# A change to a kernel

A Trainium2 kernel in raw Bass. Each change is traced through the code before it is run; then its result is given, and at the end why.

## The inputs

From the reference program:

~~~python
D_MODEL = 1024
BATCH = 1
SEQ = 256
DEPTH = 1
DEC_BATCH = 8
DEC_SEQ = 8
PAST_LEN = 2048
PAGE_SIZE = 128
D_MIX = D_MODEL
D_CONV = D_MIX // 2
D_HGRN = D_MIX - D_CONV
CONV_WIDTH = 3
CONV_GROUPS = 8
HGRN_EXPAND = 128
HGRN_HEADS = D_HGRN // HGRN_EXPAND
DK = HGRN_EXPAND
DV = D_HGRN // HGRN_HEADS
CHUNK = 64
N_EXPERTS = 32
TOP_K = 4
D_FF = D_MODEL
SWIGLU_LIMIT = 7.0
SWIGLU_ALPHA = 1.702
EPS = 1e-6
D_PROJ = 3 * D_CONV + 4 * D_HGRN
kernel_name = "hybrid_shortconv_hgrn2_moe_step"
_drawn_inputs = setup_inputs
def setup_inputs(seed: int = 0) -> dict:
    key = jax.random.key(seed)
    ks = jax.random.split(key, 24)
    nrm = lambda k, s, sc: jax.random.normal(k, s, jnp.float32) * sc
    return {
        "x_prompt": nrm(ks[0], (BATCH, SEQ, D_MODEL), 1.0),
        "x_sample": nrm(ks[1], (DEC_BATCH, DEC_SEQ, D_MODEL), 1.0),
        "state_conv": nrm(ks[2], (DEPTH, DEC_BATCH, CONV_WIDTH - 1, D_CONV), 1.0),
        "state_hgrn": nrm(ks[3], (DEPTH, DEC_BATCH, HGRN_HEADS, DK, DV), 0.3),
        "lb_logits": nrm(ks[4], (DEPTH + 1, D_HGRN), 0.5),
        "norm_mix_w": 1.0 + nrm(ks[5], (DEPTH, D_MODEL), 0.02),
        "w_in": nrm(ks[6], (DEPTH, D_MODEL, D_PROJ), D_MODEL ** -0.5),
        "conv_w": nrm(ks[7], (DEPTH, CONV_WIDTH, D_CONV), CONV_WIDTH ** -0.5),
        "conv_b": nrm(ks[8], (DEPTH, D_CONV), 0.01),
        "gnorm_w": 1.0 + nrm(ks[9], (DEPTH, D_HGRN), 0.02),
        "w_out": nrm(ks[10], (DEPTH, D_MIX, D_MODEL), D_MIX ** -0.5),
        "norm_ffn_w": 1.0 + nrm(ks[11], (DEPTH, D_MODEL), 0.02),
        "router_w": nrm(ks[12], (DEPTH, D_MODEL, N_EXPERTS), D_MODEL ** -0.5),
        "router_b": nrm(ks[13], (DEPTH, N_EXPERTS), 0.01),
        "w_gate": nrm(ks[14], (DEPTH, N_EXPERTS, D_MODEL, D_FF), D_MODEL ** -0.5),
        "b_gate": nrm(ks[15], (DEPTH, N_EXPERTS, D_FF), 0.01),
        "w_up": nrm(ks[16], (DEPTH, N_EXPERTS, D_MODEL, D_FF), D_MODEL ** -0.5),
        "b_up": nrm(ks[17], (DEPTH, N_EXPERTS, D_FF), 0.01),
        "w_down": nrm(ks[18], (DEPTH, N_EXPERTS, D_FF, D_MODEL), D_FF ** -0.5),
        "b_down": nrm(ks[19], (DEPTH, N_EXPERTS, D_MODEL), 0.01),
        "final_norm_w": 1.0 + nrm(ks[20], (D_MODEL,), 0.02),
    }
def setup_inputs(seed=0):
    import zlib
    import numpy as np
    out = dict(_drawn_inputs(seed))
    spreads = {}
    factors = {'b_gate': 8.0, 'b_up': 22.028, 'b_down': 8.0, 'final_norm_w': 8.622}
    for name, (base, spread) in spreads.items():
        noise = np.random.default_rng([zlib.crc32(name.encode()), seed]).standard_normal(out[name].shape)
        drawn = base * np.exp(spread * noise) if base else spread * noise
        out[name] = __import__('jax').numpy.asarray(drawn.astype(out[name].dtype))
    for name, factor in factors.items():
        out[name] = (out[name] * factor).astype(out[name].dtype)
    return out
~~~

## The kernel

This version passes the check below. Parts that the changes do not touch are left out, as marked.

~~~python
import concourse.bass as bass
from concourse import mybir
from contextlib import ExitStack
def hybrid_shortconv_hgrn2_moe_step(nc, A):
    f32, bf16, u8 = mybir.dt.float32, mybir.dt.bfloat16, mybir.dt.uint8
    i32, u32 = mybir.dt.int32, mybir.dt.uint32
    ALU, ACT, AX = mybir.AluOpType, mybir.ActivationFunctionType, mybir.AxisListType
    D = 1024
    KT = D // 128
    NP, NSEQ, LS = 256, 8, 8
    NT = NP + NSEQ * LS
    TOK = [(0, 128), (128, 128), (256, 64)]
    NH = 4
    E = 32
    SLOTS = 64
    ROUNDS = NT // SLOTS
    HALF = D // 2
    WIDE = [D, D, HALF]
    TOPK = 4
    LIMIT, ALPHA, EPS = 7.0, 1.702, 1e-6
# ... lines 21 to 24 left out
    LPE = 12
    MATS = 3 * E
    GROUP_AT = (8, 12, 0, 4, 16)
    NG_ = len(GROUP_AT)
    SLOTS_IN_RING = 4 * NG_
    FIRST = 2
# ... lines 31 to 41 stand in the diff
        special = (L_S0, L_S0 + 1, L_S0 + NR, L_S0 + NR + 1, L_BIAS, L_BIAS + 1)
        return 16 * sum(1 for q in range(L % NR, L + 1, NR) if q not in special)
# ... lines 44 to 60 left out
    LAST = [0, 6, 3]
# ... lines 62 to 66 left out
    with ctx:
        def sb(name, shape, dt=f32):
            return ctx.enter_context(nc.sbuf_tensor(name, shape, dt))
        def sem(name):
            return ctx.enter_context(nc.semaphore(name))
        ring = sb("ring", [128, SLOTS_IN_RING, 2048])
        x = sb("x", [128, 2 * D + HALF])
        R1 = sb("R1", [128, 5120])
        RT = sb("RT", [128, 2560])
        R4 = sb("R4", [128, 2656])
# ... lines 77 to 79 left out
        def view(region, at, pattern=None, **kw):
            n = 1
            for v in kw.pop("shape"):
                n *= v
            ap = region[:, at:at + n]
            return ap.rearrange(pattern, **kw) if pattern else ap
        xb = [x[:, 0:D], x[:, D:2 * D], x[:, 2 * D:2 * D + HALF]]
# ... lines 87 to 92 left out
        yout = view(R1, 0, "p (b d) -> p b d", shape=(3, D), b=3)
        junk2 = view(R1, 3072, shape=(D,))
# ... lines 95 to 106 left out
        h2f = view(RT, 0, "p (b d) -> p b d", shape=(2, D), b=2)
        kTok = view(R3, 1280, "p (n d) -> p n d", shape=(10, 128), n=10)
        stP = view(RT, 0, "p (h d) -> p h d", shape=(4, 128), h=4)
        tailT = view(RT, 512, shape=(512,))
# ... lines 111 to 125 stand in the diff
        roundStart = consts[:, 546:554]
        seqMask = consts[:, 554:562]
        expId = consts[:, 562:594]
        levMask = sb("levMask", [128, NLEV, 128], u8)
        fold = sb("fold", [128, 64])
        fours = sb("fours", [128, E])
        halfIota = sb("halfIota", [128, 4 * SLOTS])
        levMaskS = sc[:, 3, 384:432].bitcast(u8).rearrange("p (l t) -> p l t", l=3)
# ... lines 134 to 143 stand in the diff
        oml = sb("oml", [128, 4])
        epsT = sb("epsT", [128, 1])
        tail = sb("tail", [128, 4, 18])
        st = sb("st", [128, 24])
# ... lines 148 to 151 left out
        ex = sb("ex", [128, 3, 4])
        comb = sb("comb", [128, 3, E + 1])
        sel = sb("sel", [128, 3, E], bf16)
        posm = sb("posm", [128, 3, E + 1])
# ... lines 156 to 162 stand in the diff
        lateIn = [sem(f"late_in{g}") for g in range(NG_)]
        endIn = sem("end_in")
# ... lines 165 to 167 left out
        s0Out, stOut, tailOut, yOut = sem("s0_out"), sem("state_out"), sem("tail_out"), sem("y_out")
        parMM, histMM, xTMM, projMM, levMM, oMM = sem("par_mm"), sem("hist_mm"), sem("xT_mm"), sem("proj_mm"), sem("lev_mm"), sem("o_mm")
# ... lines 170 to 172 left out
        wUsed = sem("w_used")
        xgMM, gtMM, xgTMM, hidTMM, scatMM = sem("xg_mm"), sem("gt_mm"), sem("xgT_mm"), sem("hidT_mm"), sem("scat_mm")
# ... lines 175 to 180 left out
        sigDone, xgOut, gtOut, hidTOut = sem("sig_done"), sem("xg_out"), sem("gt_out"), sem("hidT_out")
        finSq, finRoot = sem("fin_sq"), sem("fin_root")
# ... lines 183 to 186 left out
                                                         sem("sel_done"), sem("pos_out"))
        h2Parts, roundsDone, histOut, epsOut, maskOut = (sem("h2_parts"), sem("rounds_done"), sem("hist_out"), sem("eps_out"),
# ... lines 189 to 196 stand in the diff
        busyOut = sem("busy_out")
        identIn, foldOut, foldMM, finFoldMM, earlyP = sem("ident_in"), sem("fold_out"), sem("fold_mm"), sem("fin_fold_mm"), sem("early_p")
        rwOut = sem("rw_out")
        lgPartMM, lgPartOut = sem("lg_part_mm"), sem("lg_part_out")
        vSelDone, s0Scaled, tailIn, biasDone, biasPart, biasRest, ehDone = (sem("vsel_done"), sem("s0_scaled"), sem("tail_in"),
# ... lines 202 to 215 left out
        START = 1
        def bank(h):
            return 2 + 2 * (h % 2) + h // 2
        def credit(eng, *sems):
            for s in sems:
# ... lines 221 to 229 stand in the diff
                        one_round(r)
                        close_round(r)
# ... lines 232 to 239 stand in the diff
        def _(sp):
            def load_matrix(i, e, m):
                g = i % NG_
                at = GROUP_AT[g]
                sp.dma_start(ring[:, at:at + 4, :].rearrange("p s n -> p (s n)"), w_exp[m][e]).then_inc(groupIn[g], 16)
                sp.sem_inc(lateIn[g], 16)
            def load_half(i, e, m, half):
                g = i % NG_
                at = GROUP_AT[g] + 2 * half
                sp.dma_start(ring[:, at:at + 2, :].rearrange("p s n -> p (s n)"),
                             w_exp[m][e, :, 4 * D * half:4 * D * half + 4 * D]).then_inc((groupIn, lateIn)[half][g], 16)
# ... lines 251 to 269 left out
            sp.dma_start(rw[:], A["router_w"][0].rearrange("(k p) e -> p k e", p=128)).then_inc(routerIn, 16)
            sp.dma_start(rb[:], A["router_b"][0].partition_broadcast(128)).then_inc(routerIn, 16)
            sp.wait_ge(projMM, load_done(L_BIAS + 1 - NR))
            for m in range(3):
                for part in range(4):
                    sp.dma_start(biasRaw[32 * part:32 * part + 32, D * m:D * m + D], b_exp[m]).then_inc(biasIn, 16)
            for c in range(4):
                sp.wait_ge(projMM, load_done(L_WOUT + c - NR))
                sp.dma_start(slot_k(L_WOUT + c, D), w_out[:, 2 * c:2 * c + 2, :]).then_inc(ringIn[(L_WOUT + c) % NR], 16)
# ... lines 279 to 299 stand in the diff
                    load_half(i, e, m, 0)
                    if i == MATS - 1:
                        sp.wait_ge(wUsed, used(3))
                        load_quarter(i, e, m, 2, lateIn[i % NG_])
                        sp.wait_ge(wUsed, used(4))
                        load_quarter(i, e, m, 3, endIn)
                    else:
                        sp.wait_ge(wUsed, used(4))
                        load_half(i, e, m, 1)
# ... lines 309 to 336 stand in the diff
            sp.wait_ge(tailOut, 32)
        @block.gpsimd
        def _(pool):
# ... lines 340 to 346 left out
            for p in range(2):
                pool.tensor_tensor(vSel[p], v[:, 2, 128 * p:128 * p + 128].unsqueeze(1).broadcast_to([128, 4, 128]),
                                   seqMask[:, 0:4].unsqueeze(2).broadcast_to([128, 4, 128]), ALU.mult).then_inc(vSelDone, 1)
# ... lines 350 to 354 left out
            def pick(value, par):
                pool.sem_inc(aloneP, 1)
                pool.tensor_copy(eh[:, par, :], expCol[:, value].broadcast_to([128, SLOTS])).then_inc(ehDone, 1)
            pool.wait_ge(tailIn, 1)
            def one_round(r):
                pool.wait_ge(ehDone, r * (E + 1) + START)
# ... lines 361 to 371 stand in the diff
            further_rounds(pool, one_round)
        @block.scalar
        def _(act):
            credit(act, sigDone, xgOut, gtOut, hidTOut, yHigh, yMid)
            act.dma_start(parRows[:], A["par_rows"]).then_inc(parIn, 16)
            act.dma_start(histRows[0:16, :], A["state_conv"][0].rearrange("b w c -> (b w) c")).then_inc(histIn, 16)
            act.wait_ge(epsOut, 1)
            act.activation(st[:, 22:23], epsT[:], ACT.Sqrt).then_inc(warm, 1)
            for b in range(3):
# ... lines 381 to 384 left out
                if b < 2:
                    act.wait_ge(ssqDone, b + 1)
                    total = st[:, b:b + 1]
# ... lines 388 to 479 left out
            def bring_table(func, n):
                act.wait_ge(warm, n)
                act.activation(st[:, 22:23], epsT[:], func).then_inc(warm, 1)
# ... lines 483 to 499 left out
            act.activation(tailT[0:18, :], ps[0:18, 7, :], ACT.Copy).then_inc(tailTOut, 1)
            act.wait_ge(tailTOut, 1)
            act.dma_start(A["new_conv_prompt"][0, 0], tailT[0:2, :]).then_inc(tailOut, 16)
# ... lines 503 to 559 stand in the diff
            def did(ins, s=step):
                ins.then_inc(s, 1)
                count[s.name] = count.get(s.name, 0) + 1
                return s, count[s.name]
            def need(*done):
# ... lines 565 to 571 stand in the diff
            did(dve.memset(u[:, :, 0:2], 0.0))
            did(dve.memset(comb[:], 0.0))
            did(dve.memset(posm[:], 0.0))
            did(dve.memset(lg[:], 0.0))
            def scale_rows(b):
                dve.wait_ge(rootDone, b + 1)
                need(did(dve.reciprocal(st[:, 6 + b:7 + b], st[:, 3 + b:4 + b])))
                TS(xs[b], xb[b], st[:, 6 + b:7 + b], None, ALU.mult).then_inc(scaleDone, 1)
            LB, CW, CB, GN, NM, NF, NG = 0, 8, 20, 24, 28, 36, 44
            def norm_columns(b):
                t0, n = TOK[b]
# ... lines 583 to 821 left out
            def one_round(r):
                p0, e0 = r * (E + 1), r * E
                def prepare(m, col):
                    dve.wait_ge(xgMM, m + START)
                    dve.wait_ge(gtMM, m + START)
                    for b in range(3):
                        ins = spread(b, col)
                    ins.then_inc(prep, 1)
                def keep_gates(m, col, par):
                    dve.tensor_copy(gates[:, par, :], comb[:, :, col].rearrange("p b o -> p (b o)")).then_inc(gatesDone, 1)
                def gathered(m):
                    dve.wait_ge(xgTMM, m + 1 + START)
                    TT(xgT.rearrange("p (c a s) -> p c a s", c=4, a=2),
# ... lines 835 to 846 stand in the diff
                    dve.wait_ge(yMid, e + START)
                    TT(yrest, ps[:, 2, :], ysb[0], ALU.subtract).then_inc(yRest, 1)
# ... lines 849 to 854 stand in the diff
                else:
                    count_rounds()
                gathered(p0)
                if isinstance(r, int):
                    weigh(0, 3)
                keep_gates(p0, slice(0, 1), buf(0))
                if isinstance(r, int):
# ... lines 862 to 920 stand in the diff
            pe.wait_ge(busyOut, 1)
# ... lines 922 to 928 stand in the diff
                return ins
            for b in range(3):
# ... lines 931 to 934 left out
                if b == 0:
                    pe.wait_ge(ssqDone, 3)
                    pe.wait_ge(foldOut, 1)
                    sum_halves(st[:, 2:3], ps[:, 7, 0:1]).then_inc(foldMM, 1)
# ... lines 939 to 1190 left out
            def one_round(r):
                p0, e0 = r * (E + 1), r * E
                def gather(m):
                    pe.wait_ge(prep, m + 1 + START)
                    pe.wait_ge(xgTOut, m + START)
                    if not isinstance(m, int) or m > 0:
                        gather_block(0)
                        gather_block(1)
                    gather_block(2).then_inc(xgMM, 1)
                def turn_gates(m):
                    pe.wait_ge(roundsDone, 1)
                    pe.wait_ge(prep, m + 1 + START)
                    pe.wait_ge(gtOut, m + START)
                    for b, (t0, n) in enumerate(TOK):
                        ins = MM(ps[:, 5, t0:t0 + n], P[0:n, b, :], identb[0:n, 0:n], start=True, stop=True)
                    ins.then_inc(gtMM, 1)
                def turn(m):
                    pe.wait_ge(xgOut, m + 1 + START)
# ... lines 1209 to 1233 stand in the diff
                    for k in range(KT):
                        if k == 0:
# ... lines 1236 to 1246 stand in the diff
                            if k // 2 < len(between):
                                between[k // 2]()
                def fourth(ap, c):
                    return ap.rearrange("p (q j) -> p j q", j=4)[:, c, :]
                half_c = lambda ap: (lambda k: ap[:, 128 * (k % 4) + 64 * (k // 4):128 * (k % 4) + 64 * (k // 4) + 64])
                gather(p0)
                turn_gates(p0)
                if isinstance(r, int):
                    stay_busy(1)
# ... lines 1256 to 1327 stand in the diff
        ("new_hgrn_sample", (1, 8, 4, 128, 128))]
def _constants():
    import numpy as np
# ... lines 1331 to 1339 left out
    return consts, np.ascontiguousarray(np.stack(lev, axis=1).astype(np.float32))
def kernel(**inputs):
# ... lines 1342 to 1344 left out
    nc = bacc.Bacc("TRN2", target_bir_lowering=False, num_devices=1, dynamic_dma_scratch_size=1024)
# ... lines 1346 to 1353 stand in the diff
    for n, shape in _OUT:
# ... lines 1355 to 1358 left out
~~~

## The check

Each version is built for the chip and then run in the instruction-level simulator with its race detector on. The run must end, and the outputs must be finite and agree with the reference within bounds. A version can fail by a data race, a semaphore race, a deadlock, NaN or inf, wrong values, a read of memory that it has not written, or a refusal by the build. The simulator fills memory that was never written with NaN and refuses most reads of bytes that still belong to an earlier tile.

## Change 1, to the kernel above

~~~diff
--- before.py
+++ after.py
@@ -31,11 +31,17 @@
     PER_LOOP = NG_
     LOOPS = (E - FIRST) // PER_LOOP
     ML = 3 * PER_LOOP
+    I_GATE, I_UP, I_DOWN = [0] + [3 * j - 1 for j in range(1, E)], [1] + [3 * j for j in range(1, E)], [3 * j + 4 for j in range(E - 1)] + [MATS - 1]
+    BEFORE_LOOP = I_GATE[FIRST]
     HALVES_TO, HALVES_FROM = 12, MATS - 12
+    def matrix_of(i):
+        for m, at in enumerate((I_GATE, I_UP, I_DOWN)):
+            if i in at:
+                return at.index(i), m
+    def used_after(at, j):
+        return 4 * (at[j] + 1)
     def buf(j):
-        return (0, 1, 0, 1, 2)[(j - FIRST) % PER_LOOP]
-    def buf_before(j):
-        return buf(j - 1) if j else buf(E - 1)
+        return j % PER_LOOP
     def loads_of(g):
         return len(range(g, MATS, NG_))
     def ring_value(L):
@@ -111,15 +117,19 @@
         x2T = view(R1, 3840, "p (k t) -> p k t", shape=(8, 128), k=8)
         lgPart = view(R1, 4864, shape=(128,))
         ga, gs, gu, xgs, xgT = [view(RT, 512 * n, shape=(512,)) for n in range(5)]
-        hidT, gt, hid, yrest = ga, gs, gu, xgs
+        gt, hid, yrest, yLast = gs, gu, xgs, xgT
+        hidT = view(R1, 3840, shape=(512,))
         ysb = R1[:, 4608:5120].bitcast(bf16).rearrange("p (s d) -> p s d", s=2)
         ysb = [ysb[:, 0, :], ysb[:, 1, :], R4[:, 2400:2656].bitcast(bf16)]
+        gates = view(R4, 1856, "p (n b) -> p n b", shape=(PER_LOOP, 3), n=PER_LOOP)
         cv = view(R4, 0, "p (c t) -> p c t", shape=(4, NT), c=4)
         u = view(R4, 1280, "p (c t) -> p c t", shape=(4, NT + 2 + 2 * NSEQ), c=4)
         junk = view(R4, 0, shape=(D,))
         bias3 = R4[:, 0:1536].bitcast(bf16).rearrange("p (m d) -> p m d", m=3)
         oh = view(R4, 1536, "p (b k e) -> p b k e", shape=(3, TOPK, E), b=3, k=TOPK)
-        PT = R4[:, 1920:2400].bitcast(bf16).rearrange("p (n t) -> p n t", n=3)
+        PT = [R4[:, at:at + NT // 2].bitcast(bf16) for at in (1920, 2080, 2240, 1536, 1696)]
+        fnwAll = ring[:, GROUP_AT[1], :]
+        fnw = [fnwAll[:, 0:D], fnwAll[:, 0:D], fnwAll[:, D:D + HALF]]
         consts = sb("consts", [128, 128 * 4 + 34 + 8 + 8 + 32])
         ident, tri, ones, iota2 = [consts[:, 128 * n:128 * n + 128] for n in range(4)]
         expCol = consts[:, 512:546]
@@ -134,10 +144,9 @@
         trib = sb("trib", [128, 128], bf16)
         onesb = sb("onesb", [128, 128], bf16)
         identb = sb("identb", [128, 128], bf16)
-        gates = sb("gates", [128, 3, 3])
         rw = sb("rw", [128, 8, E])
         rb = sb("rb", [128, E])
-        parRows = sb("parRows", [60, 128])
+        parRows = sb("parRows", [52, 128])
         par = sb("par", [128, 52])
         lbW = sb("lbW", [128, 5, 4])
         lb = sb("lb", [128, 4])
@@ -156,7 +165,8 @@
         cmax = sb("cmax", [128, 1])
         roundsT = sb("rounds", [128, 1], i32)
         P = sb("P", [128, 4, 2 * SLOTS], bf16)
-        eh = sb("eh", [128, 3, SLOTS], bf16)
+        eh = sb("eh", [128, PER_LOOP, SLOTS], bf16)
+        PTLast = sb("PTLast", [128, NT])
         ps = ctx.enter_context(nc.psum_tensor("ps", [128, 8, 512], f32))
         ringIn = [sem(f"ring_in{s}") for s in range(NR)]
         groupIn = [sem(f"group_in{g}") for g in range(NG_)]
@@ -189,8 +199,8 @@
                                                          sem("mask_out"))
         prep, gatesDone, aDone, uDone, tDone = sem("prep"), sem("gates_done"), sem("a_done"), sem("u_done"), sem("t_done")
         hidDone, xgTOut, accDone = sem("hid_done"), sem("xgT_out"), sem("acc_done")
-        posShift, moeDone, finDone, normed = sem("pos_shift"), sem("moe_done"), sem("fin_done"), sem("normed")
-        lastMM, fnwMM = sem("last_mm"), sem("fnw_mm")
+        posShift, finDone, normed = sem("pos_shift"), sem("fin_done"), sem("normed")
+        finScale, fnwIn, ptLastOut = sem("fin_scale"), sem("fnw_in"), sem("pt_last_out")
         yHigh, yRest, yMid, yLow = sem("y_high"), sem("y_rest"), sem("y_mid"), sem("y_low")
         aloneP, aloneV, aloneT = sem("alone_pool"), sem("alone_dve"), sem("alone_pe")
         warm = sem("warm")
@@ -221,9 +231,12 @@
                 eng.sem_inc(s, START)
         def count_of_rounds(eng):
             return eng.value_load(roundsT[0:1, :], min_val=1, max_val=ROUNDS)
-        def further_rounds(eng, one_round, close_round=lambda r: None, rounds=None):
+        def further_rounds(eng, one_round, close_round=lambda r: None, rounds=None, ending=lambda: None):
             rounds = count_of_rounds(eng) if rounds is None else rounds
-            with eng.If(rounds > 1):
+            with eng.If(rounds < 2):
+                ending()
+                eng.nop()
+            with eng.Else():
                 close_round(0)
                 with eng.Fori(1, ROUNDS) as r:
                     with eng.If(rounds > r):
@@ -232,8 +245,7 @@
                         eng.nop()
                     with eng.Else():
                         eng.nop()
-                eng.nop()
-            with eng.Else():
+                ending()
                 eng.nop()
         block = ctx.enter_context(nc.Block())
         @block.sync
@@ -279,21 +291,21 @@
             for i in range(2):
                 for before in range(GROUP_AT[i], GROUP_AT[i] + 4):
                     sp.wait_ge(projMM, load_done(before))
-                load_matrix(i, 0, i)
+                load_matrix(i, *matrix_of(i))
             sp.wait_ge(stSOut, NH)
             sp.dma_start(A["new_hgrn_sample"][0].rearrange("b h k v -> k (b h) v"), s0).then_inc(s0Out, 16)
             sp.wait_ge(mixDone, NH)
             sp.wait_ge(stSMM, 2)
             sp.wait_ge(vSelDone, 2)
-            load_half(4, 1, 1, 0)
+            load_half(4, *matrix_of(4), 0)
             sp.wait_ge(s0Out, 16)
             sp.wait_ge(biasDone, 1)
-            load_matrix(2, 0, 2)
+            load_matrix(2, *matrix_of(2))
             sp.wait_ge(woutMM, 3)
-            load_matrix(3, 1, 0)
-            load_half(4, 1, 1, 1)
+            load_matrix(3, *matrix_of(3))
+            load_half(4, *matrix_of(4), 1)
             for i in range(NG_, MATS):
-                e, m = i // 3, i % 3
+                e, m = matrix_of(i)
                 used = lambda n: 4 * (i - NG_) + n + START
                 if i < HALVES_TO or i >= HALVES_FROM:
                     sp.wait_ge(wUsed, used(2))
@@ -309,28 +321,36 @@
                 else:
                     sp.wait_ge(wUsed, used(4))
                     load_matrix(i, e, m)
-                if i % ML == 3 * FIRST - 1 and 3 * FIRST < i < MATS - 1:
-                    sp.sem_inc(endIn, 16)
             sp.wait_ge(roundsDone, 1)
+            NEXT = MATS - NG_ + 2
             def all_loads(r):
-                for i in range(3 * FIRST):
+                for i in range(BEFORE_LOOP):
                     sp.wait_ge(wUsed, r * (LPE * E) + 4 * max(0, i - NG_ + 1) + START)
-                    load_matrix(i, i // 3, i % 3)
+                    load_matrix(i, *matrix_of(i))
                 with sp.Fori(0, LOOPS) as it:
-                    for n in range(ML):
-                        i = 3 * FIRST + n
+                    for i in range(BEFORE_LOOP, BEFORE_LOOP + ML):
                         sp.wait_ge(wUsed, r * (LPE * E) + it * (4 * ML) + (4 * (i - NG_ + 1) + START))
-                        load_matrix(i, it * PER_LOOP + i // 3, i % 3)
-                    sp.sem_inc(endIn, 16)
-            further_rounds(sp, all_loads)
+                        j, m = matrix_of(i)
+                        load_matrix(i, it * PER_LOOP + j, m)
+                sp.wait_ge(wUsed, r * (LPE * E) + 4 * (MATS - NG_) + START)
+                load_matrix(MATS - 1, E - 1, 2)
+                sp.sem_inc(endIn, 16)
+                sp.wait_ge(wUsed, r * (LPE * E) + 4 * NEXT + START)
             yp = A["y_prompt"][0].rearrange("(b p) d -> b p d", p=128)
             ys = A["y_sample"].rearrange("s t d -> (s t) d")
-            for b in range(2):
-                sp.wait_ge(finDone, b + 1)
-                sp.dma_start(yp[b], yout[:, b, :]).then_inc(yOut, 16)
-            sp.wait_ge(finDone, 3)
-            for half in range(2):
-                sp.dma_start(ys[:, HALF * half:HALF * half + HALF], yout[64 * half:64 * half + 64, 2, 0:HALF]).then_inc(yOut, 16)
+            def outputs():
+                sp.wait_ge(wUsed, 4 * NEXT + START)
+                sp.dma_start(fnw[0], A["final_norm_w"].partition_broadcast(128)).then_inc(fnwIn, 16)
+                for half in range(2):
+                    w = A["final_norm_w"][HALF * half:HALF * half + HALF]
+                    sp.dma_start(fnw[2][64 * half:64 * half + 64], w.partition_broadcast(64)).then_inc(fnwIn, 16)
+                for b in range(2):
+                    sp.wait_ge(finDone, b + 1)
+                    sp.dma_start(yp[b], yout[:, b, :]).then_inc(yOut, 16)
+                sp.wait_ge(finDone, 3)
+                for half in range(2):
+                    sp.dma_start(ys[:, HALF * half:HALF * half + HALF], yout[64 * half:64 * half + 64, 2, 0:HALF]).then_inc(yOut, 16)
+            further_rounds(sp, all_loads, ending=outputs)
             sp.wait_ge(yOut, 64)
             sp.wait_ge(s0Out, 16)
             sp.wait_ge(stOut, 16)
@@ -361,11 +381,10 @@
                 pool.wait_ge(wUsed, r * (LPE * E) + START)
                 pick(slice(0, 1), buf(0))
                 for j in range(FIRST):
-                    pool.wait_ge(wUsed, r * (LPE * E) + LPE * j + START)
                     pick(slice(j + 1, j + 2), buf(j + 1))
                 with pool.Fori(0, LOOPS) as it:
                     for j in range(FIRST, FIRST + PER_LOOP):
-                        pool.wait_ge(wUsed, r * (LPE * E) + (it * (LPE * PER_LOOP) + LPE * j) + START)
+                        pool.wait_ge(wUsed, r * (LPE * E) + (it * (LPE * PER_LOOP) + used_after(I_GATE, j - 1)) + START)
                         pick(bass.ds(it * PER_LOOP + (j + 1), 1), buf(j + 1))
             one_round(0)
             pool.wait_ge(roundsDone, 1)
@@ -503,57 +522,76 @@
             act.dma_start(A["new_conv_sample"][0].rearrange("b w c -> (b w) c"), tailT[2:18, :]).then_inc(tailOut, 16)
             def one_round(r):
                 p0, e0 = r * (E + 1), r * E
-                def keep_rows(m, scattered):
+                def keep_rows(m, split):
                     act.wait_ge(xgMM, m + 1 + START)
                     act.wait_ge(xgTMM, m + START)
-                    act.wait_ge(yLow, scattered + START)
+                    act.wait_ge(yLow, split + START)
                     act.activation(xgs, ps[:, 3, :], ACT.Copy).then_inc(xgOut, 1)
                 def keep_slots(m, scattered, par):
                     act.wait_ge(gtMM, m + 1 + START)
                     act.wait_ge(scatMM, scattered + START)
-                    act.activation(PT[:, par, :], ps[:, 5, 0:NT], ACT.Copy).then_inc(gtOut, 1)
+                    act.activation(PT[par], ps[:, 5, 0:NT], ACT.Copy).then_inc(gtOut, 1)
+                def sigmoid(e):
+                    act.wait_ge(aDone, e + 1 + START)
+                    act.wait_ge(hidDone, e + START)
+                    act.activation(gs, ga, ACT.Sigmoid, scale=ALPHA).then_inc(sigDone, 1)
+                def keep_hidden(e):
+                    act.wait_ge(hidTMM, e + 1 + START)
+                    act.activation(hidT, ps[:, 4, :], ACT.Copy).then_inc(hidTOut, 1)
                 keep_rows(p0, e0)
                 keep_slots(p0, e0 * 3, buf(0))
                 if isinstance(r, int):
                     for b in range(3):
                         exps(b)
                     bring_table(ACT.Sigmoid, 2)
+                sigmoid(e0)
+                keep_rows(p0 + 1, e0)
+                keep_hidden(e0)
+                keep_slots(p0 + 1, e0 * 3, buf(1))
                 def experts(it, these):
                     for j in these:
                         e = e0 + (it * PER_LOOP + j)
                         m = p0 + (it * PER_LOOP + (j + 1))
-                        act.wait_ge(aDone, e + 1 + START)
-                        act.wait_ge(hidDone, e + START)
-                        act.activation(gs, ga, ACT.Sigmoid, scale=ALPHA).then_inc(sigDone, 1)
-                        keep_rows(m, e)
-                        act.wait_ge(hidTMM, e + 1 + START)
-                        act.wait_ge(wUsed, e * LPE + START)
-                        act.activation(hidT, ps[:, 4, :], ACT.Copy).then_inc(hidTOut, 1)
-                        keep_slots(m, e * 3 + 3, buf(j + 1))
-                        act.wait_ge(wUsed, e * LPE + LPE + START)
-                        act.wait_ge(scatMM, e * 3 + 3 + START)
+                        before = e0 + (it * PER_LOOP + (j - 1))
+                        sigmoid(e)
+                        keep_rows(m, before)
+                        keep_slots(m, before * 3, buf(j + 1))
+                        act.wait_ge(wUsed, r * (LPE * E) + it * (LPE * PER_LOOP) + used_after(I_DOWN, j - 1) + START)
+                        act.wait_ge(scatMM, before * 3 + START)
                         act.activation(ysb[0], ps[:, 2, :], ACT.Copy).then_inc(yHigh, 1)
-                        act.wait_ge(yRest, e + 1 + START)
+                        keep_hidden(e)
+                        act.wait_ge(yRest, before + 1 + START)
                         act.activation(ysb[1], yrest, ACT.Copy).then_inc(yMid, 1)
-                experts(0, range(FIRST))
+                experts(0, range(1, FIRST))
                 with act.Fori(0, LOOPS) as it:
                     experts(it, range(FIRST, FIRST + PER_LOOP))
+                act.wait_ge(gtOut, p0 + E + START)
+                act.wait_ge(scatMM, e0 * 3 + START)
+                act.activation(PTLast[:], PT[buf(E - 1)], ACT.Copy).then_inc(ptLastOut, 1)
+                act.wait_ge(wUsed, (r + 1) * (LPE * E) + START)
+                act.wait_ge(xgTOut, p0 + (E + 1) + START)
+                act.activation(yLast[:, 0:256], ps[:, 2, 0:256], ACT.Copy).then_inc(yHigh, 1)
+                act.sem_inc(yMid, 1)
+            def norms():
+                bring_table(ACT.Sqrt, 3)
+                for b in range(3):
+                    act.wait_ge(accDone, 3 * (E - 1) + b + 1 + START)
+                    if b:
+                        act.wait_ge(finSq, b)
+                    act.activation(junk2[:, 0:WIDE[b]], xb[b], ACT.Square, accum_out=st[:, b:b + 1]).then_inc(finSq, 1)
+                    if b < 2:
+                        act.wait_ge(finSq, b + 1)
+                        total = st[:, b:b + 1]
+                    else:
+                        act.wait_ge(finFoldMM, 1)
+                        total = ps[:, 5, 0:1]
+                    act.activation(st[:, 3 + b:4 + b], total, ACT.Sqrt, bias=epsT[:], scale=1.0 / D).then_inc(finRoot, 1)
+            def close_round(r):
+                act.wait_ge(accDone, (r + 1) * (3 * E) + START)
+                act.nop()
             one_round(0)
             act.wait_ge(roundsDone, 1)
-            further_rounds(act, one_round)
-            bring_table(ACT.Sqrt, 3)
-            for b in range(3):
-                act.wait_ge(moeDone, b + 1)
-                if b:
-                    act.wait_ge(finSq, b)
-                act.activation(junk2[:, 0:WIDE[b]], xb[b], ACT.Square, accum_out=st[:, b:b + 1]).then_inc(finSq, 1)
-                if b < 2:
-                    act.wait_ge(finSq, b + 1)
-                    total = st[:, b:b + 1]
-                else:
-                    act.wait_ge(finFoldMM, 1)
-                    total = ps[:, 3, 0:1]
-                act.activation(st[:, 3 + b:4 + b], total, ACT.Sqrt, bias=epsT[:], scale=1.0 / D).then_inc(finRoot, 1)
+            further_rounds(act, one_round, close_round, ending=norms)
         @block.vector
         def _(dve):
             count = {}
@@ -565,7 +603,6 @@
                 for s, n in done:
                     dve.wait_ge(s, n)
             credit(dve, posShift, prep, gatesDone, yRest, yLow, aDone, uDone, tDone, hidDone, xgTOut, accDone)
-            dve.sem_inc(accDone, 3)
             TT, TS, STT = dve.tensor_tensor, dve.tensor_scalar, dve.scalar_tensor_tensor
             did(dve.memset(epsT[:], EPS), epsOut)
             dve.memset(busy, 1.0).then_inc(busyOut, 1)
@@ -835,12 +872,12 @@
                        ps[:, 3, :].rearrange("p (c a s) -> p c a s", c=4, a=2),
                        par[:, NG:NG + 8].rearrange("p (a c) -> p c a", a=2).unsqueeze(3).broadcast_to([128, 4, 2, SLOTS]),
                        ALU.mult).then_inc(xgTOut, 1)
-                def add_rows(m0, e, par):
-                    dve.wait_ge(gatesDone, m0 + START)
+                def add_rows(m0, e, par, banks=(6, 6, 6)):
+                    dve.wait_ge(gatesDone, m0 + 1 + START)
                     for b in range(3):
                         dve.wait_ge(scatMM, e * 3 + (b + 1) + START)
                         dve.wait_ge(accDone, e * 3 + b + START)
-                        rows = ps[:, 6:8, :].rearrange("p a n -> p (a n)") if b < 2 else ps[:, 6, :]
+                        rows = ps[:, banks[b]:banks[b] + 2, :].rearrange("p a n -> p (a n)") if b < 2 else ps[:, banks[b], :]
                         STT(xb[b], rows, gates[:, par, b:b + 1], xb[b], ALU.mult, ALU.add).then_inc(accDone, 1)
                 def split_rows(e):
                     dve.wait_ge(yHigh, e + 1 + START)
@@ -849,6 +886,10 @@
                     dve.wait_ge(yMid, e + 1 + START)
                     dve.wait_ge(yRest, e + 1 + START)
                     TT(ysb[2], yrest, ysb[1], ALU.subtract).then_inc(yLow, 1)
+                if not isinstance(r, int):
+                    dve.wait_ge(prep, p0 + START)
+                    dve.sem_inc(aloneV, 1)
+                    TS(posm[:], posm[:], -float(SLOTS), None, ALU.add).then_inc(posShift, 1)
                 dve.wait_ge(posShift, r + START)
                 if not isinstance(r, int):
                     prepare(p0, slice(0, 1))
@@ -862,59 +903,55 @@
                     dve.wait_ge(tailOut, 32)
                     dve.wait_ge(roundsDone, 1)
                     rounds.append(count_of_rounds(dve))
+                def gate_up(e, m, col, j, used, rows=()):
+                    prepare(m, col)
+                    if rows:
+                        add_rows(*rows)
+                    dve.wait_ge(wUsed, used + used_after(I_GATE, j) + START)
+                    TS(ga, ps[:, 0, :], LIMIT, None, ALU.min).then_inc(aDone, 1)
+                    dve.wait_ge(aDone, e + 1 + START)
+                    dve.wait_ge(sigDone, e + 1 + START)
+                    TT(gt, ga, gs, ALU.mult).then_inc(tDone, 1)
+                    dve.wait_ge(wUsed, used + used_after(I_UP, j) + START)
+                    dve.wait_ge(hidTMM, e + START)
+                    TS(gu, ps[:, 1, :], LIMIT, -LIMIT, ALU.min, ALU.max).then_inc(uDone, 1)
+                    dve.wait_ge(tDone, e + 1 + START)
+                    dve.wait_ge(uDone, e + 1 + START)
+                    STT(hid, gu, 1.0, gt, ALU.add, ALU.mult).then_inc(hidDone, 1)
+                    keep_gates(m, col, buf(j + 1))
+                    gathered(m)
+                gate_up(e0, p0 + 1, slice(1, 2), 0, r * (LPE * E))
                 def experts(it, these):
                     for j in these:
                         e = e0 + (it * PER_LOOP + j)
                         m = p0 + (it * PER_LOOP + (j + 1))
                         col = slice(j + 1, j + 2) if isinstance(it, int) else bass.ds(it * PER_LOOP + (j + 1), 1)
-                        prepare(m, col)
-                        if not isinstance(e, int) or e > 0:
-                            add_rows(p0 + (it * PER_LOOP + j), e, buf_before(j))
-                        dve.wait_ge(wUsed, e * LPE + 4 + START)
-                        TS(ga, ps[:, 0, :], LIMIT, None, ALU.min).then_inc(aDone, 1)
-                        dve.wait_ge(aDone, e + 1 + START)
-                        dve.wait_ge(sigDone, e + 1 + START)
-                        TT(gt, ga, gs, ALU.mult).then_inc(tDone, 1)
-                        dve.wait_ge(wUsed, e * LPE + 8 + START)
-                        dve.wait_ge(hidTMM, e + START)
-                        TS(gu, ps[:, 1, :], LIMIT, -LIMIT, ALU.min, ALU.max).then_inc(uDone, 1)
-                        dve.wait_ge(tDone, e + 1 + START)
-                        dve.wait_ge(uDone, e + 1 + START)
-                        STT(hid, gu, 1.0, gt, ALU.add, ALU.mult).then_inc(hidDone, 1)
-                        dve.wait_ge(accDone, e * 3 + 3 + START)
-                        keep_gates(m, col, buf(j + 1))
-                        gathered(m)
-                        split_rows(e)
-                experts(0, range(FIRST))
+                        rows = (p0 + (it * PER_LOOP + (j - 2)), e0 + (it * PER_LOOP + (j - 2)), buf(j - 2)) if j > 1 else ()
+                        gate_up(e, m, col, j, r * (LPE * E) + it * (LPE * PER_LOOP), rows)
+                        split_rows(e0 + (it * PER_LOOP + (j - 1)))
+                experts(0, range(1, FIRST))
                 with dve.Fori(0, LOOPS) as it:
                     experts(it, range(FIRST, FIRST + PER_LOOP))
-                dve.wait_ge(prep, p0 + (E + 1) + START)
-                dve.sem_inc(aloneV, 1)
-                TS(posm[:], posm[:], -float(SLOTS), None, ALU.add).then_inc(posShift, 1)
-                dve.wait_ge(accDone, (e0 + E) * 3 + START)
-                dve.wait_ge(xgTOut, (r + 1) * (E + 1) + START)
-                dve.sem_inc(aloneV, 1)
+                add_rows(p0 + (E - 2), e0 + (E - 2), buf(E - 2))
+                dve.wait_ge(wUsed, (r + 1) * (LPE * E) + START)
+                dve.wait_ge(xgTOut, p0 + (E + 1) + START)
+                dve.tensor_copy(yLast[:, 256:512], ps[:, 2, 256:512]).then_inc(yLow, 1)
+                dve.sem_inc(yRest, 1)
+                add_rows(p0 + (E - 1), e0 + (E - 1), buf(E - 1), LAST)
             rounds = []
             one_round(0)
-            further_rounds(dve, one_round, rounds=rounds[0])
-            def final_scale(b):
-                fnw = ps[:, 4:6, :].rearrange("p a n -> p (a n)") if b < 2 else ps[:, 2, :]
-                dve.wait_ge(finRoot, b + 1)
-                need(did(dve.reciprocal(st[:, 6 + b:7 + b], st[:, 3 + b:4 + b])))
-                STT(yout[:, b, 0:WIDE[b]], xb[b], st[:, 6 + b:7 + b], fnw, ALU.mult, ALU.mult).then_inc(finDone, 1)
-            for b in range(3):
-                dve.wait_ge(lastMM, b + 1)
-                rows = ps[:, LAST[b]:LAST[b] + 2, :].rearrange("p a n -> p (a n)") if b < 2 else ps[:, LAST[b], :]
-                STT(xb[b], rows, gates[:, buf(E - 1), b:b + 1], xb[b], ALU.mult, ALU.add).then_inc(moeDone, 1)
-            dve.wait_ge(moeDone, 3)
-            dve.wait_ge(fnwMM, 1)
-            for b in range(3):
-                final_scale(b)
+            def scales():
+                dve.wait_ge(fnwIn, 48)
+                for b in range(3):
+                    dve.wait_ge(finRoot, b + 1)
+                    dve.reciprocal(st[:, 6 + b:7 + b], st[:, 3 + b:4 + b]).then_inc(finScale, 1)
+                    dve.wait_ge(finScale, b + 1)
+                    STT(yout[:, b, 0:WIDE[b]], xb[b], st[:, 6 + b:7 + b], fnw[b], ALU.mult, ALU.mult).then_inc(finDone, 1)
+            further_rounds(dve, one_round, rounds=rounds[0], ending=scales)
         @block.tensor
         def _(pe):
             MM, TR = pe.matmul, pe.transpose
             credit(pe, wUsed, xgMM, gtMM, xgTMM, hidTMM, scatMM)
-            pe.sem_inc(scatMM, 3)
             def keep_busy(n):
                 for _ in range(n):
                     MM(ps[:, 1, :], busy[:, 0:128], busy[:, 128:640], start=True, stop=True)
@@ -922,7 +959,7 @@
             keep_busy(8)
             pe.wait_ge(identIn, 16)
             pe.wait_ge(parIn, 16)
-            TR(ps[:, 0, 0:52], parRows[0:52], ident[0:52, 0:52]).then_inc(parMM, 1)
+            TR(ps[:, 0, 0:52], parRows[:], ident[0:52, 0:52]).then_inc(parMM, 1)
             def sum_halves(column, out):
                 for half in range(2):
                     ins = MM(out[64 * half:64 * half + 64], fold[:], column, start=True, stop=True)
@@ -1209,25 +1246,28 @@
                     for c in range(4):
                         ins = TR(ps[:, 3, 128 * c:128 * c + 128], fourth(xgs, c), ident)
                     ins.then_inc(xgTMM, 1)
-                def scatter(b, e, par):
+                def scatter(b, e, m, par):
                     t0, n = TOK[b]
+                    if b == 0:
+                        pe.wait_ge(yLow, e + 1 + START)
+                        pe.wait_ge(yMid, e + 1 + START)
+                        pe.wait_ge(gtOut, m + 1 + START)
                     pe.wait_ge(accDone, e * 3 + b + START)
                     if n == 64:
                         pe.sem_inc(aloneT, 1)
                     for part in range(3):
                         for half in range(2):
                             to = ps[:, 6 + half, :] if b < 2 else ps[64 * half:64 * half + 64, 6, :]
-                            ins = MM(to, PT[64 * half:64 * half + 64, par, t0:t0 + n],
+                            ins = MM(to, PT[par][64 * half:64 * half + 64, t0:t0 + n],
                                      ysb[part][64 * half:64 * half + 64, :], start=(part == 0), stop=(part == 2))
                     ins.then_inc(scatMM, 1)
-                def product(mat, bank, lhs, e, it, j, between=(), operand=None):
+                def product(mat, lhs, i, it, par, between=(), operand=None):
                     shape, cols = (in_fours, half_of) if mat < 2 else (lambda ap: ap, lambda ap, half: ap[:, 512 * half:512 * half + 512])
                     for half in range(2):
-                        MM(shape(ps[64 * half:64 * half + 64, bank, :]), eh[:, buf(j), :], cols(bias3[:, mat, :], half),
+                        MM(shape(ps[64 * half:64 * half + 64, mat, :]), eh[:, par, :], cols(bias3[:, mat, :], half),
                            start=True, stop=False)
                     if operand:
                         pe.wait_ge(*operand)
-                    i = 3 * j + mat
                     g = i % NG_
                     at = GROUP_AT[g]
                     arrived = r * (16 * loads_of(g)) + it * (16 * ML // NG_) + 16 * (i // NG_) + 16
@@ -1236,11 +1276,11 @@
                             pe.wait_ge(groupIn[g], arrived)
                         if k == 4:
                             pe.wait_ge(lateIn[g], arrived)
-                        if k == 6 and i == 3 * (FIRST + PER_LOOP) - 1:
-                            pe.wait_ge(endIn, (r * LOOPS + it) * 16 + 16)
+                        if k == 6 and i == MATS - 1:
+                            pe.wait_ge(endIn, r * 16 + 16)
                         w = ring[:, at + k // 2, D * (k % 2):D * (k % 2) + D]
                         for half in range(2):
-                            ins = MM(shape(ps[64 * half:64 * half + 64, bank, :]), lhs(k), cols(w, half),
+                            ins = MM(shape(ps[64 * half:64 * half + 64, mat, :]), lhs(k), cols(w, half),
                                      start=False, stop=(k == KT - 1))
                         if k % 2:
                             ins.then_inc(wUsed, 1)
@@ -1256,72 +1296,68 @@
                 turn(p0)
                 if isinstance(r, int):
                     stay_busy(3)
+                def gate_up(e, m, j, it, between=()):
+                    pe.wait_ge(ehDone, m + START)
+                    pe.wait_ge(xgTOut, m + START)
+                    pe.wait_ge(aDone, e + START)
+                    product(0, half_c(xgT), I_GATE[j], it, buf(j), between)
+                    pe.wait_ge(uDone, e + START)
+                    product(1, half_c(xgT), I_UP[j], it, buf(j))
+                    gather(m + 1)
+                def down(e, j, it, between):
+                    pe.wait_ge(yRest, e + START)
+                    product(2, half_c(hidT), I_DOWN[j], it, buf(j), between, operand=(hidTOut, e + 1 + START))
+                def turn_hidden(e):
+                    pe.wait_ge(hidDone, e + 1 + START)
+                    pe.wait_ge(hidTOut, e + START)
+                    for c in range(4):
+                        ins = TR(ps[:, 4, 128 * c:128 * c + 128], fourth(hid, c), ident)
+                    ins.then_inc(hidTMM, 1)
+                gate_up(e0, p0, 0, 0)
+                turn_hidden(e0)
+                turn_gates(p0 + 1)
+                turn(p0 + 1)
                 def experts(it, these):
                     for j in these:
-                        e = e0 + (it * PER_LOOP + j)
-                        m0 = p0 + (it * PER_LOOP + j)
-                        m = p0 + (it * PER_LOOP + (j + 1))
-                        def scatter_before(b, e=e, m0=m0, j=j):
-                            if b == 0:
-                                pe.wait_ge(yLow, e + START)
-                                pe.wait_ge(yMid, e + START)
-                                pe.wait_ge(gtOut, m0 + START)
-                            scatter(b, e, buf_before(j))
-                        pe.wait_ge(ehDone, m + START)
-                        pe.wait_ge(xgTOut, m + START)
-                        pe.wait_ge(aDone, e + START)
-                        product(0, 0, half_c(xgT), e, it, j, [lambda: None] + [lambda b=b: scatter_before(b) for b in range(3)]
-                                if not isinstance(e, int) or e > 0 else [])
-                        pe.wait_ge(uDone, e + START)
-                        product(1, 1, half_c(xgT), e, it, j)
-                        gather(m)
-                        pe.wait_ge(hidDone, e + 1 + START)
-                        pe.wait_ge(hidTOut, e + START)
-                        for c in range(4):
-                            ins = TR(ps[:, 4, 128 * c:128 * c + 128], fourth(hid, c), ident)
-                        ins.then_inc(hidTMM, 1)
-                        turn_gates(m)
-                        turn(m)
-                        pe.wait_ge(yRest, e + START)
-                        product(2, 2, half_c(hidT), e, it, j, operand=(hidTOut, e + 1 + START))
-                experts(0, range(FIRST))
+                        e, m = e0 + (it * PER_LOOP + j), p0 + (it * PER_LOOP + j)
+                        before = e0 + (it * PER_LOOP + (j - 1))
+                        after = p0 + (it * PER_LOOP + (j + 1))
+                        e2, m2 = e0 + (it * PER_LOOP + (j - 2)), p0 + (it * PER_LOOP + (j - 2))
+                        gate_up(e, m, j, it, [lambda: None] + [lambda b=b: scatter(b, e2, m2, buf(j - 2)) for b in range(3)] if j > 1 else [])
+                        down(before, j - 1, it, [lambda: turn_gates(after), lambda: turn(after)])
+                        turn_hidden(e)
+                experts(0, range(1, FIRST))
                 with pe.Fori(0, LOOPS) as it:
                     experts(it, range(FIRST, FIRST + PER_LOOP))
+                down(e0 + (E - 1), E - 1, 0, [lambda b=b: scatter(b, e0 + (E - 2), p0 + (E - 2), buf(E - 2)) for b in range(3)])
+                pe.wait_ge(ptLastOut, r + 1)
+                pe.wait_ge(yHigh, e0 + E + START)
+                pe.wait_ge(yLow, e0 + E + START)
+                pe.wait_ge(xgTOut, p0 + (E + 1) + START)
+                for b, (t0, n) in enumerate(TOK):
+                    if b == 1:
+                        pe.wait_ge(accDone, (e0 + (E - 1)) * 3 + START)
+                    for half in range(2):
+                        to = ps[:, LAST[b] + half, :] if b < 2 else ps[64 * half:64 * half + 64, LAST[b], :]
+                        ins = MM(to, PTLast[64 * half:64 * half + 64, t0:t0 + n], yLast[64 * half:64 * half + 64, :],
+                                 start=True, stop=True)
+                    ins.then_inc(scatMM, 1)
             def close_round(r):
                 p0, e0 = r * (E + 1), r * E
                 pe.wait_ge(yMid, e0 + E + START)
-                pe.wait_ge(yLow, e0 + E + START)
+                pe.wait_ge(yRest, e0 + E + START)
                 pe.wait_ge(accDone, (e0 + E) * 3 + START)
-                pe.wait_ge(xgTOut, p0 + (E + 1) + START)
                 pe.wait_ge(gtOut, p0 + (E + 1) + START)
                 pe.sem_inc(aloneT, 1)
+            def fold_final():
+                pe.wait_ge(gtOut, (E + 1) + START)
+                pe.wait_ge(finSq, 3)
+                sum_halves(st[:, 2:3], ps[:, 5, 0:1]).then_inc(finFoldMM, 1)
             one_round(0)
             pe.wait_ge(roundsDone, 1)
-            further_rounds(pe, one_round, close_round)
-            pe.wait_ge(accDone, E * 3 + START)
-            pe.wait_ge(xgTOut, (E + 1) + START)
-            pe.wait_ge(gtOut, (E + 1) + START)
-            for part, ready in enumerate((yHigh, yMid, yLow)):
-                pe.wait_ge(ready, E + START)
-                for b, (t0, n) in enumerate(TOK):
-                    for half in range(2):
-                        to = ps[:, LAST[b] + half, :] if b < 2 else ps[64 * half:64 * half + 64, LAST[b], :]
-                        ins = MM(to, PT[64 * half:64 * half + 64, buf(E - 1), t0:t0 + n],
-                                 ysb[part][64 * half:64 * half + 64, :], start=(part == 0), stop=(part == 2))
-                    if part == 2:
-                        ins.then_inc(lastMM, 1)
-            FN = 52
-            for k in range(D // 128):
-                row = ident[0:FN + 8, FN + k:FN + k + 1]
-                at = 128 * (k % 4)
-                MM(ps[:, 4 + k // 4, at:at + 128], row.broadcast_to([FN + 8, 128]), parRows[:], start=True, stop=True)
-                half = slice(64 * (k // 4), 64 * (k // 4) + 64)
-                ins = MM(ps[half, 2, at:at + 128], row.broadcast_to([FN + 8, 64]), parRows[:], start=True, stop=True)
-            ins.then_inc(fnwMM, 1)
-            pe.wait_ge(finSq, 3)
-            sum_halves(st[:, 2:3], ps[:, 3, 0:1]).then_inc(finFoldMM, 1)
+            further_rounds(pe, one_round, close_round, ending=fold_final)
 _IN = ["x_prompt", "x_sample", "state_conv", "state_hgrn", "w_in", "w_out", "router_w", "router_b", "w_gate", "b_gate",
-       "w_up", "b_up", "w_down", "b_down"]
+       "w_up", "b_up", "w_down", "b_down", "final_norm_w"]
 _ROWS = ["lb_logits", "conv_w", "conv_b", "gnorm_w", "norm_mix_w", "norm_ffn_w"]
 _OUT = [("y_prompt", (1, 256, 1024)), ("y_sample", (8, 8, 1024)), ("new_conv_prompt", (1, 1, 2, 512)),
         ("new_hgrn_prompt", (1, 1, 4, 128, 128)), ("new_conv_sample", (1, 8, 2, 512)),
@@ -1346,8 +1382,7 @@
     arrays = {n: np.ascontiguousarray(inputs[n]) for n in _IN}
     arrays["par_rows"] = np.concatenate([np.ascontiguousarray(inputs[n]).reshape(-1, 128) for n in _ROWS])
     fours = np.ascontiguousarray(inputs["norm_ffn_w"]).reshape(128, 2, 4).transpose(1, 2, 0).reshape(8, 128)
-    last = np.ascontiguousarray(inputs["final_norm_w"]).reshape(8, 128)
-    arrays["par_rows"] = np.concatenate([arrays["par_rows"], fours, last])
+    arrays["par_rows"] = np.concatenate([arrays["par_rows"], fours])
     arrays["consts"], arrays["lev_mask"] = _constants()
     aps = {n: nc.dram_tensor("in_" + n, a.shape, mybir.dt.from_np(a.dtype), kind="ExternalInput").ap()
            for n, a in arrays.items()}
~~~

### Trace

1. Hunks, in order.
 - Schedule tables: `I_GATE`, `I_UP`, `I_DOWN`, `matrix_of`, `used_after`, `BEFORE_LOOP`; `buf(j) = j % PER_LOOP`.
 - Views: `hidT` to R1 3840..4352, `yLast` on `xgT`, `gates` to R4 1856, five `PT` slices, `fnw` in ring slot 12.
 - `parRows` 52 rows; `eh` five deep; new `PTLast`.
 - Semaphores: `moeDone`, `lastMM`, `fnwMM` go; `finScale`, `fnwIn`, `ptLastOut` come.
 - `further_rounds`: branches swapped, `ending` added.
 - sync: loads in the new order, one `endIn` credit per further round, `fnw` loads and outputs in `ending`.
 - gpsimd: `pick` waits follow `I_GATE`.
 - scalar: expert loop skewed, `PTLast` and `yLast` copies, norms in `ending`.
 - vector: `accDone` extra credit gone, `gate_up`, lagged `add_rows`/`split_rows`, last copy, `scales`.
 - tensor: `scatMM` extra credit gone, `gate_up`/`down`/`turn_hidden`, fp32 last scatter, `fold_final`.
 - Host: `final_norm_w` becomes an input.

2. Matrix order. `I_GATE` = 0,2,5,...,92; `I_UP` = 1,3,6,...,93; `I_DOWN` = 4,7,...,94,95. TensorE runs gate_up(0) = 0,1; gate_up(1) = 2,3; down(0) = 4; gate_up(2) = 5,6; down(1) = 7; finally down(31) = 95. That equals the load order. Loop trips cover 5..94 in six groups of 15, and 15 % 5 = 0 keeps the group. For i = 19, `matrix_of` gives down 5; at it = 5 that is down 30, i = 94. This closes.

3. Arrival values. For i = 95, g = 0, `arrived` = 16*19+16 = 320, and `loads_of(0)` = 20. `endIn` reaches 16 in round 0 by the last quarter and r*16+16 later by `sp.sem_inc(endIn, 16)`. This agrees with `pe.wait_ge(endIn, r * 16 + 16)`.

4. Does `fnw` overwrite weights in use? Slot 12 is group 1, whose last matrix is i = 91, used at 4*92 = 368. The DMA waits for 4*93+START. Three DMAs give 48, and `dve.wait_ge(fnwIn, 48)` is the full count. Closed.

5. Five-deep buffers. `PT[(j+1)%5]` last served expert j-4. `keep_slots(m, before * 3, ...)` waits for 3(j-1) scatters, which covers experts up to j-2. The gates of expert j-2 are in slot (j-2)%5 while slot (j+1)%5 is written; the slots differ. `PT[3]`, `PT[4]` and `gates` lie on `oh` (R4 1536..1920). ACT's first write to `PT[3]` follows `gtMM` for m = 3, hence `prep`, hence the VectorE routing. The body of `weigh` is left out, so nothing rests on it.

6. Split chain. At trip j ACT makes `yHigh` for j-1 after down(j-1) and after 3(j-1) scatters. VectorE's `split_rows(j-1)` follows `gathered(j+1)`, so TensorE has finished turning `xgs` before `yrest` overwrites it. The scatter of j-2 inside gate_up(j) needs `yLow` count j-1, made at VectorE trip j-1. No cycle appears there. Each of `yHigh`, `yRest`, `yMid`, `yLow` counts 32 per round with the last explicit increments.

7. Last scatter. Banks 0 and 1 were read before `hidDone` of expert 31. Bank 3 is guarded by `xgTOut` p0+33+START. Banks 6 and 7 wait for `accDone` (e0+31)*3+START. `PTLast` waits for the previous round's scatters. Both operands are fp32. Closed.

8. Now TensorE's read of `xgT`. The writer is VectorE's `gathered(m)`, which ends in `.then_inc(xgTOut, 1)`. It runs for m = 0, 1, ..., 32, so `gathered(m)` brings the value to m+1+START. The end-of-round wait agrees: `pe.wait_ge(xgTOut, p0 + (E + 1) + START)` means all 33. `gather(m)` waits for `m + START`, meaning that `gathered(m-1)` has freed bank 3.

9. The old code set `m = p0 + (it * PER_LOOP + (j + 1))` and then waited `pe.wait_ge(xgTOut, m + START)`, so expert j waited for `gathered(j)`. The new call is `gate_up(e, m, j, it, ...)` with `m = p0 + (it * PER_LOOP + j)`, and inside it stands `pe.wait_ge(xgTOut, m + START)`. That is one lower. With m = 0 it asks for value 1, which `credit(dve, ... xgTOut ...)` alone provides.

10. Does another wait cover expert 0? TensorE does `gather(p0)`, `turn_gates(p0)`, `turn(p0)`, `stay_busy(3)`, then `gate_up(e0, p0, 0, 0)`. In it, `aDone` at e0+START holds by credit. `product(0, half_c(xgT), ...)` has no `operand`; at k = 0 and k = 4 it waits only for `groupIn` and `lateIn`, which count weight DMAs. `gathered(p0)` itself waits for `xgTMM` 1+START, raised by `turn(p0)`. It therefore starts after that transpose, on another engine. Nothing makes the first matmuls on `xgT` wait for it. The Trainium skill's architecture overview states that engines run in parallel and synchronise only through semaphores, so dummy matmuls in between order nothing.

11. Expert 1: TensorE does `turn(p0 + 1)` and then `gate_up` with m = 1, which asks for value 2, that is `gathered(0)`. `gathered(1)` waits for that very turn, and its write to `xgT` is unordered with TensorE's read.
 Middle trip j = 10: gate_up(10) follows `turn_hidden(9)`, which waits for `hidDone` count 10. VectorE raises that before `gathered(10)` in the same `gate_up`. The wait asks for xgTOut count 10, that is `gathered(9)`. Last trip j = 31 is the same. The later `gather(m + 1)` does wait for count m+1, but only after both products have been issued.

12. The same shift affects `ehDone`. `pick` of expert j brings the count to j+1 (33 per round, as `r * (E + 1) + START` shows). `pe.wait_ge(ehDone, m + START)` with m = j asks for count j only. TensorE may read `eh[:, buf(j), :]` before GpSimd's write of expert j is ordered. For expert 0 no later wait on the pick precedes the bias matmul.

13. Could the shift be harmless because the write is always early? For `xgT` at expert 1 the write cannot start before the preceding transposes finish, while the product's matmuls follow those transposes on the same queue. The missing order is present on every schedule.

14. Weighing. The load order, buffers, last scatter and final norm hold in the printed lines. The deciding fault is the `xgTOut` wait in TensorE's `gate_up`, one too low, joined by the `ehDone` wait. It is met at the first expert of round 0. A race detector should report the TensorE read of `xgT` (or `eh`) against the VectorE (or GpSimd) write. Stale values could follow, but the unordered pair is the expected first report.

Verdict before the run: it fails with a data race (chance of passing: 4 in 100).

### Result

The version failed with a data race.

~~~text
RaceCondition: Single-core race (core 0)
READ(eh) without proper synchronization with prior op WRITE(eh) which is Pool instruction #14, but this READ is only synchronized with Pool instructions through #13.
Prior Instruction I-644 :  PL TensorCopy out=[dt.bfloat16@eh_set:[[320, 128], [1, 64]]] in=[dt.float32@consts_set+512:[[594, 128], [0, 64]]]  update:S[eh_done]++1
Current Instruction I-4005 :  PE Matmult wait:S[a_done]>=1 out=[dt.float32@ps_set:[[4096, 64], [1, 512]]] in=[dt.bfloat16@R4_set:[[5312, 128], [8, 128], [1, 4]], dt.bfloat16@eh_set:[[320, 128], [1, 64]]] start_tensor_calc=True stop_tensor_calc=False tile_size=(128, 64) tile_position=(0, 0) 
~~~

## Trying a fix

Step 12 found it: the message's Pool `TensorCopy` into `eh` is instruction #14, while TensorE's first bias `Matmult` is ordered only through #13, because `ehDone` is awaited one pick too low. The `xgTOut` wait beside it, steps 9 to 11, has the same slip.

~~~diff
--- before.py
+++ after.py
@@ -1298,6 +1298,6 @@
                     stay_busy(3)
                 def gate_up(e, m, j, it, between=()):
-                    pe.wait_ge(ehDone, m + START)
-                    pe.wait_ge(xgTOut, m + START)
+                    pe.wait_ge(ehDone, m + 1 + START)
+                    pe.wait_ge(xgTOut, m + 1 + START)
                     pe.wait_ge(aDone, e + START)
                     product(0, half_c(xgT), I_GATE[j], it, buf(j), between)
~~~

Pick m and `gathered(m)` both bring their counts to m + 1 + START, so the two waits now cover the writes of `eh` and `xgT` that expert m reads. Neither should deadlock: `turn(m)` precedes `gate_up` for m, and the pick waits only for gate products of expert m - 2 or earlier. The counts elsewhere agree when recounted. The reuse of `oh` by `gates` and `PT`, whose surroundings are partly left out, is the main remaining risk. Chance of passing: 77 in 100.

The patched version failed with a data race.

~~~text
PsumBankConflict: PSUM bank conflict (core 0): DVE READ(ps) and the earlier Activation READ(ps) both use PSUM bank 2, partitions 0-31, and nothing orders them: the earlier instruction is Activation instruction #267 and engine DVE is only synchronized with Activation instructions through #265. Two engines may not access one 2048-byte PSUM bank within the same 32-partition quadrant at the same time, reads included and whether or not their bytes overlap (here partitions 0-127 on Activation and 0-127 on DVE): the bank is one single-ported RAM per partition and the hardware does not arbitrate. On trn2 the NEFF runs to completion and NRT reports TRAINIUM_NC_ERROR_TYPE_PSUM_COLLISION (NRT_EXEC_COMPLETED_WITH_ERR, code 1004), a colliding read can return corrupted data and a colliding Activation or DVE write is mostly dropped; measured for every pairing of a PE write, an Activation read or write and a DVE read or write in one block, clean across quadrants and across banks. Order the two with a semaphore wait, or put them on different banks. (neuron-cc's scheduler fences such pairs, in a pass 
~~~

### A second try, on top of the first

The first fault is gone, and another that it hid now shows; the message is cut in its closing bracket. Activation instruction #267 reads PSUM bank 2, and the vector engine is ordered only through #265. Counted back, #265 is the `yMid` copy of expert 30, which `split_rows` awaited, #266 copies into `PTLast` and #267 is `yLast[:, 0:256]`. The change's `dve.tensor_copy(yLast[:, 256:512], ps[:, 2, 256:512])` reads the same bank and partitions after the same two waits, on `wUsed` and `xgTOut`; neither engine waits for the other. Disjoint columns do not help. The repair here orders the pair. Activation raises `yHigh` 31 times in the expert trips and once here, so its copy brings e0 + E + START, which the vector engine can await. The other printed pair of bank 2 readers of one expert's product, the `yHigh` copy and `split_rows`, waits on `yHigh`.

~~~diff
--- before.py
+++ after.py
@@ -936,4 +936,5 @@
                 dve.wait_ge(wUsed, (r + 1) * (LPE * E) + START)
                 dve.wait_ge(xgTOut, p0 + (E + 1) + START)
+                dve.wait_ge(yHigh, e0 + E + START)
                 dve.tensor_copy(yLast[:, 256:512], ps[:, 2, 256:512]).then_inc(yLow, 1)
                 dve.sem_inc(yRest, 1)
~~~

The wait puts the vector read of bank 2 after the Activation read. It cannot close a cycle: that Activation copy needs `wUsed`, earlier scatters and `gathered` of column 32, all of which come before the new wait, and TensorE awaits both copies anyway. No count changes. What remains is the ending behind it, with `fnw`, `norms`, `scales` and the swapped branches, which the simulator may not have reached; recounted, their waits agree. Chance of passing: 80 in 100.

The patched version passed the check.

The pass confirms that the second patch orders the two reads of bank 2 and that no further fault lay behind them in the check; the patched version was not run on a chip. It cures the fault by giving up the overlap of the two half copies into `yLast`, which the change had allowed. The first patch's `ehDone` line answers its message. Its `xgTOut` line follows from the code and was not tested alone.

## Why change 1 failed

A wait on a producer's semaphore that is to cover this producer must ask for no less than the count that the producer reaches, and a starting credit can satisfy one that is too low. This comes from the code: the removed loop body set `m` from `(j + 1)`, so the same waits covered the write that each expert reads. The change passes an `m` made from `j` and left the waits as they were.

The second rule is for PSUM. The Trainium skill's PSUM page states that two engines which access one bank in the same quadrant at the same time collide, reads included, whichever columns each takes. Before the change, VectorE read an expert's down product in bank 2 only in `split_rows`, after its wait for `yHigh`. The half copy at the end of the round had no such wait.

A chip is open to harm too. The `eh` write may happen to be early. At expert 1, however, the `xgT` write starts only after the transposes, and on TensorE only the bias matmuls and the waits for weights stand between those and the reads of `xgT`, so stale activations are possible there (not run).

The trace in hindsight. The verdict before the run was right. Step 12 found the reported pair, and steps 8 to 11 found the same shift on `xgTOut`. Only the `eh` half is shown by the message. The `xgT` half rests on the code, and the patched version has neither.

Step 14 is false in "last scatter ... hold in the printed lines". ScalarE read `ps[:, 2, 0:256]` and VectorE read `ps[:, 2, 256:512]` with nothing between them to order them, and the run of the first try flagged that pair. Step 7 closed the last scatter after testing its destination banks, and did not test the evacuation of bank 2. The patched version keeps both halves and makes VectorE wait for `yHigh`.

Step 5 left `weigh` open. The check passed on the patched version with `gates`, `PT[3]` and `PT[4]` lying on `oh` as the change put them.

To carry over. When a loop body becomes a helper and its index argument shifts from j+1 to j, recompute every wait inside it against the producer's count, starting with expert 0, where a starting credit can satisfy the wait. When a PSUM evacuation is split over ScalarE and VectorE, check that the two halves do not use one bank in the same quadrant unordered.
